# A change to a kernel

A Trainium2 kernel in Tile. Each change is traced through the code before it is run; then its result is given, and at the end why.

## The inputs

From the reference program:

~~~python
D_MODEL = 2048
BATCH = 1
SEQ = 1024
DEPTH = 1
DEC_BATCH = 8
DEC_SEQ = 8
PAST_LEN = 8192
PAGE_SIZE = 128
D_MIX = D_MODEL
W_A = D_MIX // 2
W_B = D_MIX - W_A
N_HEADS_A = 8
HB_A = W_A // N_HEADS_A
N_GROUPS_B = 16
CONV_A = 4
CONV_B = 31
LRU_C = 8.0
D_IN = 2 * W_A + 3 * W_B
EPS = 1e-6
kernel_name = "hymba_style_rglru_conformer_conv_step"
_drawn_inputs = setup_inputs
def setup_inputs(seed: int = 0) -> dict:
    key = jax.random.key(seed)
    ks = jax.random.split(key, 24)
    f = jnp.float32
    nrm = lambda k, s, sc: jax.random.normal(k, s, f) * sc
    a_base = jax.random.uniform(ks[12], (DEPTH, W_A), f, 0.9, 0.999)
    return {
        "x_prompt": nrm(ks[0], (BATCH, SEQ, D_MODEL), 1.0),
        "x_sample": nrm(ks[1], (DEC_BATCH, DEC_SEQ, D_MODEL), 1.0),
        "state_lru_h": nrm(ks[2], (DEPTH, DEC_BATCH, W_A), 0.5),
        "state_lru_conv": nrm(ks[3], (DEPTH, DEC_BATCH, CONV_A - 1, W_A), 0.5),
        "state_glu_conv": nrm(ks[4], (DEPTH, DEC_BATCH, CONV_B - 1, W_B), 0.5),
        "norm_gain": 1.0 + nrm(ks[5], (DEPTH, D_MODEL), 0.02),
        "w_in": nrm(ks[6], (DEPTH, D_MODEL, D_IN), D_MODEL ** -0.5),
        "conv_a_w": nrm(ks[7], (DEPTH, CONV_A, W_A), CONV_A ** -0.5),
        "conv_a_b": nrm(ks[8], (DEPTH, W_A), 0.01),
        "gate_a_w": nrm(ks[9], (DEPTH, N_HEADS_A, HB_A, HB_A), HB_A ** -0.5),
        "gate_a_b": nrm(ks[10], (DEPTH, W_A), 0.01),
        "gate_x_w": nrm(ks[11], (DEPTH, N_HEADS_A, HB_A, HB_A), HB_A ** -0.5),
        "gate_x_b": nrm(ks[13], (DEPTH, W_A), 0.01),
        "lru_param": jnp.log(a_base) - jnp.log1p(-a_base),
        "conv_b_w": nrm(ks[14], (DEPTH, CONV_B, W_B), CONV_B ** -0.5),
        "conv_b_b": nrm(ks[15], (DEPTH, W_B), 0.01),
        "ln_b_gain": 1.0 + nrm(ks[16], (DEPTH, W_B), 0.02),
        "ln_b_bias": nrm(ks[17], (DEPTH, W_B), 0.01),
        "w_out": nrm(ks[18], (DEPTH, D_MIX, D_MODEL), D_MIX ** -0.5),
        "final_gain": 1.0 + nrm(ks[19], (D_MODEL,), 0.02),
    }
def setup_inputs(seed=0):
    import zlib
    import numpy as np
    out = dict(_drawn_inputs(seed))
    spreads = {}
    factors = {'gate_a_b': 26.595,
     'gate_x_b': 8.0,
     'conv_b_b': 8.0,
     'ln_b_gain': 25.063,
     'ln_b_bias': 48.103,
     'final_gain': 8.463}
    for name, (base, spread) in spreads.items():
        noise = np.random.default_rng([zlib.crc32(name.encode()), seed]).standard_normal(out[name].shape)
        drawn = base * np.exp(spread * noise) if base else spread * noise
        out[name] = __import__('jax').numpy.asarray(drawn.astype(out[name].dtype))
    for name, factor in factors.items():
        out[name] = (out[name] * factor).astype(out[name].dtype)
    return out
~~~

## The kernel

This version passes the check below.

~~~python
from contextlib import ExitStack
import concourse.bass as bass
import concourse.tile as tile
from concourse import mybir
from concourse._compat import with_exitstack
F32 = mybir.dt.float32
F32R = mybir.dt.float32r
AF = mybir.ActivationFunctionType
ALU = mybir.AluOpType
PSUM = bass.MemoryType.PSUM
DRAM = bass.MemoryType.DRAM
P = 128
D = 2048
NK = D // P
W = 1024
NC = W // P
SEQ = 1024
DB = 8
DS = 8
NS = DB * DS
T = SEQ + NS
NT = SEQ // P + 1
CA = 4
CB = 31
G0 = 512
G1 = T - G0
LRU_C = 8.0
EPS = 1e-6
A_CONV = (0, 1, 3)
A_GATE = (2, 4, 6)
WARM = 8
URGENT = 200
LATER = 400
LN_AT = (0, 4, 6)
TAPS = {"xa": 3, "ga": 1, "gg": 2, "vb": 2}
C_BW = 0
C_BB = C_BW + CB
C_LG = C_BB + 1
C_LB = C_LG + 1
C_AW = C_LB + 1
C_AB = C_AW + CA
C_RB = C_AB + 1
C_XB = C_RB + 1
C_LP = C_XB + 1
NPAR = C_LP + 1
CHUNKS = ((0, 512, 0, 0), (512, 320, 1, 0), (832, 256, 1, 320))
ACH = ((0, 364), (364, 364), (728, 360))
US = (CB - 1) + SEQ
UW = CB - 1 + DS
AS = (CA - 1) + SEQ
AW = CA - 1 + DS
@with_exitstack
def hybrid_layer_kernel(
    ctx: ExitStack,
    tc: tile.TileContext,
    xT: bass.AP,
    x: bass.AP,
    w_in: bass.AP,
    w_out: bass.AP,
    gates: bass.AP,
    par: bass.AP,
    ngain: bass.AP,
    fgain: bass.AP,
    st_h: bass.AP,
    st_a: bass.AP,
    st_b: bass.AP,
    y: bass.AP,
    o_hp: bass.AP,
    o_ap: bass.AP,
    o_bp: bass.AP,
    o_hs: bass.AP,
    o_as: bass.AP,
    o_bs: bass.AP,
):
    nc = tc.nc
    V, S, G, PE = nc.vector, nc.scalar, nc.gpsimd, nc.tensor
    cp = ctx.enter_context(tc.tile_pool(name="cp", bufs=1))
    xp = ctx.enter_context(tc.tile_pool(name="xp", bufs=1))
    wp = ctx.enter_context(tc.tile_pool(name="wp", bufs=3))
    dp = ctx.enter_context(tc.tile_pool(name="dp", bufs=1, space=DRAM))
    ps = ctx.enter_context(tc.tile_pool(name="ps", bufs=8, space=PSUM))
    def bank(name):
        return ps.tile([P, 512], F32, tag="bank", name=name)
    ng = cp.tile([P, NK], F32, name="ng")
    eps = cp.tile([P, 1], F32, name="eps")
    prm = cp.tile([P, NC, NPAR], F32, name="prm")
    sta = cp.tile([P, NC, DB * (CA - 1)], F32, name="sta")
    sth = cp.tile([P, NC, DB], F32, name="sth")
    sp_p = cp.tile([P, NC], F32, name="sp_p")
    sp_n = cp.tile([P, NC], F32, name="sp_n")
    stat = tc.tile_pool(name="stat", bufs=1)
    sp = stat.__enter__()
    rstd = sp.tile([P, T], F32, name="rstd")
    ssx = sp.tile([P, 2 * NT], F32, name="ssx")
    ones = sp.tile([P, T], F32, tag="wmq", name="ones", bufs=2)[:, :P]
    nc.scalar.dma_start(ng, ngain)
    G.memset(eps, EPS)
    G.memset(ones, 1.0)
    warm = cp.tile([P, 1], F32, name="warm")
    S.copy(warm, eps)
    ones_r = cp.tile([P, P], F32R, name="ones_r")
    S.copy(ones_r, ones)
    wb = bank("warm")
    for _ in range(WARM):
        PE.matmul(wb[:, :P], ones, ones, start=True, stop=True)
    def refine(r, v, t):
        V.tensor_tensor(t, r, r, ALU.mult)
        V.tensor_tensor(t, t, v, ALU.mult)
        V.tensor_scalar(t, t, -0.5, 1.5, ALU.mult, ALU.add)
        V.tensor_tensor(r, r, t, ALU.mult)
    order = []
    for i in range(NC):
        order += [("gg", i, 24 + i), ("vb", i, 16 + i), ("xa", i, i), ("ga", i, 8 + i)]
    order += [("gb", i, 32 + i) for i in range(NC)]
    NQ = 4
    KQ = NK // NQ
    units = [[(n, 2 * u + kk) for n in (0, 1) for kk in (0, 1)] for u in range(NK // 2)]
    units += [[(n, q * KQ + kk) for kk in range(KQ)] for n in range(2, len(order)) for q in range(NQ)]
    wsplit = {}
    def split_unit(g, between=None):
        if g >= len(units):
            return
        raw = wp.tile([P, KQ * P], F32, tag="wr", name=f"wr{g}", bufs=2)
        run = []
        for m, (n, k) in enumerate(units[g]):
            if run and run[-1][0] == n:
                run[-1][3] = k + 1
            else:
                run.append([n, m, k, k + 1])
        hi = wp.tile([P, KQ * P], F32R, tag="wh", name=f"wh{g}")
        lo = wp.tile([P, KQ * P], F32R, tag="wl", name=f"wl{g}")
        wsplit[g] = (hi, lo)
        def split(sl):
            with tc.high_priority(URGENT):
                S.copy(hi[:, sl], raw[:, sl])
                V.tensor_sub(lo[:, sl], raw[:, sl], hi[:, sl].bitcast(F32))
        for n, m, k0, k1 in run:
            sl = slice(m * P, (m + k1 - k0) * P)
            nc.sync.dma_start(raw[:, sl], w_in[order[n][2], :, k0 * P : k1 * P])
            if between is not None:
                split(sl)
                between()
                between = None
            elif g == 0:
                split(sl)
        if g > 0:
            split(slice(0, KQ * P))
    xs_ = []
    xg_ = []
    head = tc.tile_pool(name="head", bufs=4, reuse_waits="tile")
    hp = head.__enter__()
    def load_x(k):
        raw = hp.tile([P, T], F32, tag="xraw", name=f"xraw{k}")
        if k == 0:
            split_unit(0, lambda: nc.sync.dma_start(raw[:, :G0], xT[k, :, :G0]))
            nc.sync.dma_start(raw[:, G0:], xT[k, :, G0:])
        else:
            nc.sync.dma_start(raw, xT[k])
        h0 = xp.tile([P, G0], F32R, tag=f"h{k}", name=f"xh{k}")
        l0 = xp.tile([P, G0], F32R, tag=f"l{k}", name=f"xl{k}")
        g1 = xp.tile([P, 2 * G1], F32R, tag=f"g{k}", name=f"xg{k}")
        h1, l1 = g1[:, :G1], g1[:, G1:]
        for o, n, hi, lo in ((0, G0, h0, l0), (G0, G1, h1, l1)):
            S.activation(hi, raw[:, o : o + n], AF.Copy, scale=ng[:, k : k + 1])
            V.scalar_tensor_tensor(
                lo, raw[:, o : o + n], ng[:, k : k + 1], hi.bitcast(F32), ALU.mult, ALU.subtract
            )
        xs_.append(((h0, h1), (l0, l1)))
        xg_.append(g1)
    def project_unit(g, pts):
        hi, lo = wsplit.pop(g)
        wide, part, rest = [], [], []
        for m, (n, k) in enumerate(units[g]):
            ks = slice(m * P, (m + 1) * P)
            first, last = k == 0, k == NK - 1
            xh, xl = xs_[k]
            for src, w_t, fl, ll in ((xh, hi, first, False), (xl, hi, False, False), (xh, lo, False, last)):
                for c, (t0, tn, gr, go) in enumerate(CHUNKS[:2]):
                    to = wide if c == 0 else part
                    to.append((w_t is lo, pts[n][c][:, :tn], w_t[:, ks], src[gr][:, go : go + tn], fl, ll))
            t0, tn, gr, go = CHUNKS[2]
            both = xg_[k].rearrange("p (s t) -> p s t", s=2)[:, :, go : go + tn]
            pt = pts[n][2]
            wide.append(
                (False, pt[:, : 2 * tn].rearrange("p (s t) -> p s t", s=2), hi[:, ks], both, first, False)
            )
            rest.append((True, pt[:, :tn], lo[:, ks], xh[gr][:, go : go + tn], False, last))
        for group in (wide, part, rest):
            for _, out, w, mv, fl, ll in sorted(group, key=lambda z: z[0]):
                PE.matmul(out, w, mv, start=fl, stop=ll)
    def join(pts):
        tn = CHUNKS[2][1]
        low = sp.tile([P, tn], F32, name="low", tag="low")
        S.copy(low, pts[2][:, tn : 2 * tn])
        V.tensor_tensor(pts[2][:, :tn], pts[2][:, :tn], low, ALU.add)
    yd = [dp.tile([P, T], F32, name=f"yd{k}") for k in range(NK)]
    cbd = [dp.tile([P, T], F32, name=f"cbd{i}") for i in range(NC)]
    AHEAD = 2
    bg = []
    def pump(cnt):
        for _ in range(min(cnt, len(bg))):
            with tc.high_priority(-LATER):
                bg.pop(0)()
    pts0 = {n: [bank(f"pp{n}_{c}") for c in range(3)] for n in (0, 1)}
    load_x(0)
    load_x(1)
    split_unit(1)
    NH = NK // 2
    for u in range(NH):
        if u < NH - 1:
            load_x(2 * u + 2)
            load_x(2 * u + 3)
        else:
            nc.sync.dma_start(prm, par)
            nc.sync.dma_start(sta, st_a)
            nc.sync.dma_start(sth, st_h)
        split_unit(u + AHEAD)
        project_unit(u, pts0)
    def project(n, after):
        pts = {n: [bank(f"pp{n}_{c}") for c in range(3)]}
        for q in range(NQ):
            g = NH + (n - 2) * NQ + q
            split_unit(g + AHEAD)
            project_unit(g, pts)
            for f in hooks.pop((n, q), ()):
                f()
            pump(after)
        join(pts[n])
        return pts[n]
    def softplus_consts():
        lp = prm[:, :, C_LP]
        e = cp.tile([P, NC], F32, name="sp_e")
        s = cp.tile([P, NC], F32, name="sp_s")
        s2 = cp.tile([P, NC], F32, name="sp_s2")
        V.tensor_scalar(e, lp, -1.0, None, ALU.mult)
        V.tensor_scalar(sp_n, e, 0.0, None, ALU.max)
        V.tensor_tensor(s, lp, e, ALU.min)
        S.activation(e, s, AF.Exp)
        V.tensor_scalar(s2, e, 2.0, None, ALU.add)
        V.reciprocal(s2, s2)
        V.tensor_tensor(s, e, s2, ALU.mult)
        V.tensor_tensor(s2, s, s, ALU.mult)
        V.tensor_scalar(e, s2, 1.0 / 17.0, 1.0 / 15.0, ALU.mult, ALU.add)
        for m in (13, 11, 9, 7, 5, 3):
            V.tensor_tensor(e, e, s2, ALU.mult)
            V.tensor_scalar(e, e, 1.0 / m, None, ALU.add)
        V.tensor_tensor(e, e, s2, ALU.mult)
        V.tensor_scalar(e, e, 1.0, None, ALU.add)
        V.tensor_tensor(e, e, s, ALU.mult)
        V.scalar_tensor_tensor(sp_p, e, 2.0, sp_n, ALU.mult, ALU.add)
        V.tensor_scalar(sp_n, sp_p, -LRU_C, None, ALU.mult)
        V.tensor_scalar(sp_p, sp_p, LRU_C, None, ALU.mult)
    hooks = {}
    squares = []
    def add_squares():
        for m, d in squares:
            S.activation(d, d, AF.Square, scale=float((m / (m + 1.0)) ** 0.5))
            V.tensor_add(wmq[1], wmq[1], d)
        squares.clear()
    def at(n, q, f):
        hooks.setdefault((n + q // NQ, q % NQ), []).append(f)
    def partition_sum(pt, src, c, name):
        t0, tn = ACH[c]
        hi, lo = tt(f"{name}h{c}", F32R), tt(f"{name}l{c}", F32R)
        S.copy(hi[:, :tn], src)
        V.tensor_sub(lo[:, :tn], src, hi[:, :tn].bitcast(F32))
        PE.matmul(pt[:, :tn], ones_r, hi[:, :tn], start=True, stop=False)
        PE.matmul(pt[:, :tn], ones_r, lo[:, :tn], start=False, stop=True)
    def square_x(n):
        t0, h = n // 2 * P, n % 2
        m = min(P, T - t0)
        if n % 4 < 2:
            xt = sp.tile([P, T], F32, tag="wmq", name=f"xt{n}", bufs=2)
        else:
            xt = full(*((("cb", f"xt{n}", 1), ("sg", f"xt{n}", 2))[n % 4 - 2]))
        if n < 2:
            G.tensor_copy(xt[:, :1], xs_[NK - 2 + n][0][0][:, :1].bitcast(F32))
        G.dma_start(xt[:m, : D // 2], x[t0 : t0 + m, h * (D // 2) : (h + 1) * (D // 2)])
        c = h * NT + n // 2
        S.activation(xt[:m, : D // 2], xt[:m, : D // 2], AF.Square, accum_out=ssx[:m, c : c + 1])
    def rms_stats():
        v, r, t = (sp.tile([P, NT], F32, name=f"rms{m}") for m in range(3))
        V.tensor_tensor(v, ssx[:, :NT], ssx[:, NT:], ALU.add)
        V.tensor_scalar(v, v, 1.0 / D, EPS, ALU.mult, ALU.add)
        S.activation(r, v, AF.Sqrt)
        V.reciprocal(r, r)
        refine(r, v, t)
        for n in range(0, NT, 2):
            t0 = n * P
            tn = min(2 * P, T - t0)
            c, o = divmod(t0, 512)
            nb = -(-tn // P)
            w = min(tn, P)
            dg, hi, lo = tt(f"dg{n}"), tt(f"dh{n}", F32R), tt(f"dl{n}", F32R)
            G.affine_select(
                out=dg[:, :tn].rearrange("p (b t) -> p b t", t=w),
                in_=r[:, n : n + nb].unsqueeze(2).to_broadcast([P, nb, w]),
                pattern=[[0, nb], [1, w]],
                base=0,
                channel_multiplier=-1,
                compare_op=ALU.is_equal,
                fill=0.0,
            )
            S.copy(hi[:, :tn], dg[:, :tn])
            V.tensor_sub(lo[:, :tn], dg[:, :tn], hi[:, :tn].bitcast(F32))
            pt = bank(f"rb{n}")
            PE.matmul(pt[:, :tn], ones_r, hi[:, :tn], start=True, stop=False)
            PE.matmul(pt[:, :tn], ones_r, lo[:, :tn], start=False, stop=True)
            S.copy(rstd[:, t0 : t0 + tn], pt[:, :tn])
    def full(tag, name, bufs):
        return ka.tile([P, T], F32, tag=tag, name=name, bufs=bufs)
    def tt(name, dt=F32):
        return kb.tile([P, 364], dt, tag="t", name=name, bufs=9)
    def col(c, i):
        return prm[:, i, c : c + 1]
    def scaled(sg, pts):
        for c, (t0, tn, _, _) in enumerate(CHUNKS):
            V.tensor_tensor(sg[:, t0 : t0 + tn], pts[c][:, :tn], rstd[:, t0 : t0 + tn], ALU.mult)
    def spans(dst, off, s0, sw):
        for c, (t0, tn, _, _) in enumerate(CHUNKS):
            pn = min(tn, SEQ - t0)
            yield c, slice(0, pn), slice(t0, t0 + pn), dst[:, off + t0 : off + t0 + pn], None
            if pn < tn:
                d = dst[:, s0 : s0 + DB * sw].rearrange("p (b s) -> p b s", s=sw)[:, :, off:]
                yield c, slice(pn, tn), slice(SEQ, T), d, DS
    def fold(ap, s):
        return ap if s is None else ap.rearrange("p (b s) -> p b s", s=s)
    def b_gate(sg):
        S.activation(sg, sg, AF.Sigmoid)
        V.tensor_tensor(sg, sg, rstd, ALU.mult)
    def u_buffer(i):
        u = kb.tile([P, US + DB * UW], F32, tag="u", name=f"u{i}")
        us = u[:, US:].rearrange("p (b s) -> p b s", s=UW)
        G.memset(u[:, : CB - 1], 0.0)
        G.dma_start(us[:, :, : CB - 1], st_b[i].rearrange("p (b s) -> p b s", s=CB - 1))
        return u, us
    def b_conv(i, u, us):
        G.dma_start(o_bp[i], u[:, SEQ : SEQ + CB - 1])
        G.dma_start(o_bs[i].rearrange("p (b s) -> p b s", s=CB - 1), us[:, :, DS:])
        cb = full("cb", f"cb{i}", 1)
        cs = cb[:, SEQ:].rearrange("p (b s) -> p b s", s=DS)
        def tap(j):
            w = col(C_BW + j, i)
            if j == 0:
                V.tensor_scalar(cb[:, :SEQ], u[:, :SEQ], w, col(C_BB, i), ALU.mult, ALU.add)
                V.tensor_scalar(cs, us[:, :, :DS], w, col(C_BB, i), ALU.mult, ALU.add)
            else:
                V.scalar_tensor_tensor(cb[:, :SEQ], u[:, j : j + SEQ], w, cb[:, :SEQ], ALU.mult, ALU.add)
                V.scalar_tensor_tensor(cs, us[:, :, j : j + DS], w, cs, ALU.mult, ALU.add)
        def stats():
            G.dma_start(cbd[i], cb)
            wm, wq = wmq
            if i == 0:
                S.copy(wm, cb)
                G.memset(wq, 0.0)
                return
            d = full("sg", f"wd{i}", 2)
            V.tensor_sub(d, cb, wm)
            V.scalar_tensor_tensor(wm, d, 1.0 / (i + 1), wm, ALU.mult, ALU.add)
            squares.append((i, d))
        for j in range(CB):
            bg.append(lambda j=j: tap(j))
        bg.append(stats)
        if i > 0:
            at(4 * i + 1, 5, add_squares)
    def a_half(n, i, pts):
        xa = kb.tile([P, AS + DB * AW], F32, tag="xa", name=f"xa{i}")
        xs = xa[:, AS:].rearrange("p (b s) -> p b s", s=AW)
        G.memset(xa[:, : CA - 1], 0.0)
        G.tensor_copy(xs[:, :, : CA - 1], sta[:, i].rearrange("p (b s) -> p b s", s=CA - 1))
        for c, cs, tk, d, s in spans(xa, CA - 1, AS, AW):
            V.tensor_tensor(d, fold(pts[c][:, cs], s), fold(rstd[:, tk], s), ALU.mult)
        G.dma_start(o_ap[i], xa[:, SEQ : SEQ + CA - 1])
        G.dma_start(o_as[i].rearrange("p (b s) -> p b s", s=CA - 1), xs[:, :, DS:])
        gw = kb.tile([P, 2 * P], F32, tag="gw", name=f"gw{i}")
        nc.sync.dma_start(gw, gates[i])
        gh = kb.tile([P, 2 * P], F32R, tag="gh", name=f"gh{i}")
        gl = kb.tile([P, 2 * P], F32R, tag="gl", name=f"gl{i}")
        S.copy(gh, gw)
        V.tensor_sub(gl, gw, gh.bitcast(F32))
        out = []
        hs_ = []
        def conv(c):
            t0, tn = ACH[c]
            xc = tt(f"xc{i}_{c}")
            pn = min(tn, SEQ - t0)
            parts = [(xc[:, :pn], lambda j: xa[:, t0 + j : t0 + j + pn])]
            if pn < tn:
                parts.append((fold(xc[:, pn:tn], DS), lambda j: xs[:, :, j : j + DS]))
            for o, src in parts:
                V.tensor_scalar(o, src(0), col(C_AW, i), col(C_AB, i), ALU.mult, ALU.add)
                for j in range(1, CA):
                    V.scalar_tensor_tensor(o, src(j), col(C_AW + j, i), o, ALU.mult, ALU.add)
            ch = tt(f"ch{i}_{c}", F32R)
            cl = tt(f"cl{i}_{c}", F32R)
            S.copy(ch[:, :tn], xc[:, :tn])
            V.tensor_sub(cl[:, :tn], xc[:, :tn], ch[:, :tn].bitcast(F32))
            out.append((xc, ch, cl))
        for c in range(len(ACH)):
            at(n + 1, A_CONV[c], lambda c=c: conv(c))
            at(n + 1, A_GATE[c], lambda c=c: a_chunk(i, out[c], gh, gl, c, hs_))
    def a_chunk(i, xcs, gh, gl, c, hs_):
        t0, tn = ACH[c]
        xc, ch, cl = xcs
        pn = min(tn, SEQ - t0)
        pr, px = bank(f"pr{i}_{c}"), bank(f"px{i}_{c}")
        for pt, o in ((pr, 0), (px, P)):
            PE.matmul(pt[:, :tn], gh[:, o : o + P], ch[:, :tn], start=True, stop=False)
            PE.matmul(pt[:, :tn], gh[:, o : o + P], cl[:, :tn], start=False, stop=False)
            PE.matmul(pt[:, :tn], gl[:, o : o + P], ch[:, :tn], start=False, stop=True)
        r, ig, a, q, h = (tt(f"{nm}{i}_{c}") for nm in ("r", "ig", "a", "q", "h"))
        S.activation(r[:, :tn], pr[:, :tn], AF.Sigmoid, bias=col(C_RB, i))
        S.activation(ig[:, :tn], px[:, :tn], AF.Sigmoid, bias=col(C_XB, i))
        S.activation(a[:, :tn], r[:, :tn], AF.Exp, scale=sp_n[:, i : i + 1])
        S.activation(r[:, :tn], r[:, :tn], AF.Tanh, scale=sp_p[:, i : i + 1])
        S.activation(q[:, :tn], a[:, :tn], AF.Square)
        V.scalar_tensor_tensor(q[:, :tn], q[:, :tn], 1.0, r[:, :tn], ALU.add, ALU.mult)
        S.activation(q[:, :tn], q[:, :tn], AF.Sqrt)
        V.tensor_tensor(ig[:, :tn], ig[:, :tn], xc[:, :tn], ALU.mult)
        V.tensor_tensor(ig[:, :tn], ig[:, :tn], q[:, :tn], ALU.mult)
        if pn < tn:
            a0 = fold(a[:, pn:tn], DS)[:, :, 0]
            b0 = fold(ig[:, pn:tn], DS)[:, :, 0]
            ah = kb.tile([P, DB], F32, tag="ah", name=f"ah{i}")
            V.tensor_tensor(ah, a0, sth[:, i], ALU.mult)
            V.tensor_tensor(b0, b0, ah, ALU.add)
            V.memset(a0, 0.0)
        V.tensor_tensor_scan(
            h[:, :tn], a[:, :tn], ig[:, :tn], 0.0 if c == 0 else hs_[-1], ALU.mult, ALU.add
        )
        hs_.append(h[:, tn - 1 : tn])
        if pn < tn:
            G.dma_start(o_hp[i], h[:, pn - 1 : pn])
            hs = kb.tile([P, DB], F32, tag="hs", name=f"hs{i}")
            G.tensor_copy(hs, fold(h[:, pn:tn], DS)[:, :, DS - 1])
            G.dma_start(o_hs[i], hs)
        hb[i, c] = h
        if (i, c) in ready:
            ready.pop((i, c))()
    hb = {}
    ready = {}
    def a_out(n, i, pts):
        sg = full("sg", f"sga{i}", 2)
        scaled(sg, pts)
        S.activation(sg, sg, AF.Silu)
        def gated(c):
            t0, tn = ACH[c]
            V.tensor_tensor(sg[:, t0 : t0 + tn], hb.pop((i, c))[:, :tn], sg[:, t0 : t0 + tn], ALU.mult)
            if c == len(ACH) - 1:
                G.dma_start(yd[i], sg)
        for c in range(len(ACH)):
            if (i, c) in hb:
                gated(c)
            else:
                ready[i, c] = lambda c=c: gated(c)
    head.__exit__(None, None, None)
    wka = tc.tile_pool(name="wka", bufs=1, reuse_waits="tile")
    ka = wka.__enter__()
    wkb = tc.tile_pool(name="wkb", bufs=1, reuse_waits="tile")
    kb = wkb.__enter__()
    sg = full("sg", "sg0", 2)
    u, us = u_buffer(0)
    with tc.high_priority(LATER):
        join(pts0[0])
        join(pts0[1])
        for c, (t0, tn, _, _) in enumerate(CHUNKS):
            S.copy(sg[:, t0 : t0 + tn], pts0[0][c][:, :tn])
        for c, cs, tk, d, s in spans(u, CB - 1, US, UW):
            S.copy(d, fold(pts0[1][c][:, cs], s))
    def first_b():
        V.tensor_tensor(sg, sg, rstd, ALU.mult)
        b_gate(sg)
        for c, cs, tk, d, s in spans(u, CB - 1, US, UW):
            V.tensor_tensor(d, d, fold(sg[:, tk], s), ALU.mult)
        b_conv(0, u, us)
    G.memset(ssx, 1.0)
    for n in range(2 * NT):
        at(2, n // 4, lambda n=n: square_x(n))
    at(2, 4, rms_stats)
    wmq = []
    at(2, 4, lambda: wmq.extend(sp.tile([P, T], F32, tag="wmq", name=f"wmq{m}", bufs=2) for m in range(2)))
    at(2, 2, softplus_consts)
    at(2, 6, first_b)
    conv = None
    for n, (kind, i, ct) in enumerate(order):
        if kind == "gb":
            break
        if n < 2:
            continue
        pts = project(n, TAPS[kind] if i < NC - 1 else 4)
        if kind == "gg":
            sg = full("sg", f"sg{i}", 2)
            scaled(sg, pts)
            b_gate(sg)
        elif kind == "vb":
            pump(len(bg))
            u, us = u_buffer(i)
            for c, cs, tk, d, s in spans(u, CB - 1, US, UW):
                V.tensor_tensor(d, fold(pts[c][:, cs], s), fold(sg[:, tk], s), ALU.mult)
            b_conv(i, u, us)
        elif n == 2:
            at(n, 5, lambda n=n, i=i, pts=pts: a_half(n + 1, i, pts))
        elif kind == "xa":
            a_half(n, i, pts)
        else:
            a_out(n, i, pts)
    wm, wq = wmq
    def ln_mean():
        for c, (t0, tn) in enumerate(ACH):
            sl = slice(t0, t0 + tn)
            pt = bank(f"lm{c}")
            partition_sum(pt, wm[:, sl], c, "lm")
            d = tt(f"ld{c}")
            V.tensor_scalar(pt[:, :tn], pt[:, :tn], 1.0 / P, None, ALU.mult)
            V.tensor_tensor(d[:, :tn], wm[:, sl], pt[:, :tn], ALU.subtract)
            V.tensor_copy(wm[:, sl], pt[:, :tn])
            S.activation(d[:, :tn], d[:, :tn], AF.Square, scale=float(NC) ** 0.5)
            V.tensor_tensor(wq[:, sl], d[:, :tn], wq[:, sl], ALU.add)
    def ln_rstd():
        for c, (t0, tn) in enumerate(ACH):
            sl = slice(t0, t0 + tn)
            pv = bank(f"lv{c}")
            partition_sum(pv, wq[:, sl], c, "lv")
            v, t = tt(f"lw{c}"), tt(f"lt{c}")
            V.tensor_scalar(v[:, :tn], pv[:, :tn], 1.0 / W, EPS, ALU.mult, ALU.add)
            S.activation(wq[:, sl], v[:, :tn], AF.Sqrt)
            V.reciprocal(wq[:, sl], wq[:, sl])
            refine(wq[:, sl], v[:, :tn], t[:, :tn])
    def finish_b(i, sg):
        cb = full("cb", f"cr{i}", 1) if i % 2 else kb.tile([P, T], F32, tag="u", name=f"cr{i}")
        nc.sync.dma_start(cb, cbd[i])
        V.tensor_sub(cb, cb, wm)
        V.tensor_tensor(cb, cb, wq, ALU.mult)
        S.activation(cb, cb, AF.Silu, scale=col(C_LG, i), bias=col(C_LB, i))
        V.tensor_tensor(sg, sg, cb, ALU.mult)
        G.dma_start(yd[NC + i], sg)
    for n in range(4 * NC, 5 * NC):
        i = n - 4 * NC
        if i == 1:
            at(n, LN_AT[0], lambda: pump(len(bg)))
            at(n, LN_AT[0], add_squares)
            at(n, LN_AT[0], ln_mean)
            at(n, LN_AT[1], ln_rstd)
            at(n, LN_AT[2], lambda sg=sg0: finish_b(0, sg))
        if i > 1:
            at(n, LN_AT[2] - NQ, lambda i=i, sg=sg: finish_b(i - 1, sg))
        pts = project(n, 8)
        sg = full("sg", f"sgb{i}", 2)
        if i == 0:
            sg0 = sg
        scaled(sg, pts)
        S.activation(sg, sg, AF.Silu)
    finish_b(NC - 1, sg)
    wkb.__exit__(None, None, None)
    wka.__exit__(None, None, None)
    stat.__exit__(None, None, None)
    oa = ctx.enter_context(tc.tile_pool(name="oa", bufs=1, reuse_waits="tile"))
    ob = ctx.enter_context(tc.tile_pool(name="ob", bufs=1, reuse_waits="tile"))
    NB = D // 512
    groups = [[(t, P) for t in range(0, G0, P)], [(t, P) for t in range(G0, SEQ, P)] + [(SEQ, NS)]]
    ys = [[None] * NK, [None] * NK]
    def load_y(g, k):
        o, n = ((0, G0), (G0, G1))[g]
        raw = ob.tile([P, G1], F32, tag="yr", name=f"yr{g}_{k}", bufs=3)
        nc.sync.dma_start(raw[:, :n], yd[k][:, o : o + n])
        if g == 0:
            hi = xp.tile([P, G0], F32R, tag=f"h{k}", name=f"yh{k}")
            lo = xp.tile([P, G0], F32R, tag=f"l{k}", name=f"yl{k}")
            S.copy(hi, raw[:, :n])
            V.tensor_sub(lo, raw[:, :n], hi.bitcast(F32))
            ys[0][k] = {t: (hi[:, t : t + P], lo[:, t : t + P]) for t, _ in groups[0]}
            return
        yt = xp.tile([P, 2 * G1], F32R, tag=f"g{k}", name=f"yg{k}")
        for c0, m, h0, l0 in ((0, G0, 0, G0), (G0, NS, 2 * G0, 2 * G0 + NS)):
            hi, lo = yt[:, h0 : h0 + m], yt[:, l0 : l0 + m]
            S.copy(hi, raw[:, c0 : c0 + m])
            V.tensor_sub(lo, raw[:, c0 : c0 + m], hi.bitcast(F32))
        ys[1][k] = {
            t: (yt[:, t - G0 : t - G0 + P], yt[:, t : t + P]) for t, _ in groups[1][:-1]
        }
        ys[1][k][SEQ] = (yt[:, 2 * G0 :], None)
    steps = [(g, j, k) for g in range(2) for j in range(NB) for k in range(NK)]
    last0 = len(steps) - NK
    osplit = {}
    xtags = [f"{a}{k}" for a in "hl" for k in range(NK)]
    nz = (len(groups[1]) - 1) * NB
    spare = []
    fg = {}
    def raw_slot(s, g, j, k):
        if g == 0:
            tg = f"g{k}" if j < NB - 1 or k < NK // 2 else f"h{k - NK // 2}"
            return xp.tile([P, 512], F32, tag=tg, name=f"or{s}")
        if j < NB - 2:
            return xp.tile([P, 512], F32, tag=f"l{k}", name=f"or{s}")
        if s >= last0 and s % 2:
            return ob.tile([P, 512], F32, tag="yr", name=f"or{s}", bufs=3)
        return wp.tile([P, 512], F32, tag="wr", name=f"or{s}", bufs=2)
    def split_out(s):
        if s >= len(steps) or s in osplit:
            return
        g, j, k = steps[s]
        raw = raw_slot(s, g, j, k)
        nc.sync.dma_start(raw, w_out[k * P : (k + 1) * P, j * 512 : (j + 1) * 512])
        if s == last0:
            spare.extend(xp.tile([P, 512], F32R, tag=tg, name=f"w{tg}") for tg in xtags[nz:])
            for n in range(len(groups[0]) - 1):
                big = oa.tile([P, D], F32R, tag=f"z{n}", name=f"wz{n}")
                spare.extend(big[:, m * 512 : (m + 1) * 512] for m in range(NB))
        if s >= last0 and spare:
            hi, lo = spare.pop(0), spare.pop(0)
        else:
            hi = wp.tile([P, 512], F32R, tag="wh", name=f"oh{s}")
            lo = wp.tile([P, 512], F32R, tag="wl", name=f"ol{s}")
        with tc.high_priority(URGENT):
            S.copy(hi, raw)
            V.tensor_sub(lo, raw, hi.bitcast(F32))
        osplit[s] = (hi, lo)
    zt = {}
    ssq = {}
    def multiply(s, t, pt, cols=slice(0, 512)):
        g, j, k = steps[s]
        hi, lo = (w[:, cols] for w in osplit[s])
        yh, yl = ys[g][k][t]
        PE.matmul(pt, yh, hi, start=k == 0, stop=False)
        PE.matmul(pt, yh, lo, start=False, stop=k == NK - 1 and yl is None)
        if yl is not None:
            PE.matmul(pt, yl, hi, start=False, stop=k == NK - 1)
    def z_block(g, n, j):
        t, tn = groups[g][n]
        if g == 0 or tn < P:
            if j == 0:
                tg = n if g == 0 else len(groups[0]) - 1
                zt[t] = oa.tile([P, D], F32, tag=f"z{tg}", name=f"z{t}")
            return zt[t][:tn, j * 512 : (j + 1) * 512]
        if j == 0:
            zt[t] = []
        zt[t].append(xp.tile([P, 512], F32, tag=xtags[n * NB + j], name=f"z{t}_{j}"))
        return zt[t][j]
    def residual(g, j, n, pt, z, c0=0, cn=512, m=None):
        t, tn = groups[g][n]
        m = j if m is None else m
        js = slice(j * 512 + c0, j * 512 + c0 + cn)
        xr = ob.tile([P, 512], F32, tag="xr", name=f"xr{t}_{j}_{c0}", bufs=2)
        xr = xr[:tn, :cn]
        z = z[:, c0 : c0 + cn]
        nc.sync.dma_start(xr, x[t : t + tn, js])
        if m == 0:
            ssq[t] = ob.tile([P, NB + 1], F32, tag="ssq", name=f"ssq{t}", bufs=6)
        if tn < P:
            S.copy(z, pt[tn : 2 * tn])
            V.tensor_tensor(xr, xr, z, ALU.add)
        V.tensor_tensor(z, pt[:tn], xr, ALU.add)
        S.activation(xr, z, AF.Square, accum_out=ssq[t][:tn, m : m + 1])
        if js.stop < D:
            V.tensor_tensor(z, z, fg[0][:tn, js], ALU.mult)
            return None
        return lambda: V.tensor_tensor(z, z, fg[0][:tn, js], ALU.mult)
    def finish(g, n, parts, queue, last):
        t, tn = groups[g][n]
        v, r, w = (ob.tile([P, 1], F32, tag=f"r{m}", name=f"r{m}_{t}", bufs=2) for m in range(3))
        v, r, w = v[:tn], r[:tn], w[:tn]
        V.tensor_reduce(v, ssq[t][:tn, : parts - 1], mybir.AxisListType.X, ALU.add)
        V.tensor_scalar(v, v, 1.0 / D, EPS, ALU.mult, ALU.add)
        V.scalar_tensor_tensor(v, ssq[t][:tn, parts - 1 : parts], 1.0 / D, v, ALU.mult, ALU.add)
        S.activation(r, v, AF.Sqrt)
        last()
        V.reciprocal(r, r)
        V.scalar_tensor_tensor(w, r, r, v, ALU.mult, ALU.mult)
        V.tensor_scalar(w, w, -0.5, 1.5, ALU.mult, ALU.add)
        V.tensor_tensor(w, w, r, ALU.mult)
        z = zt.pop(t)
        if isinstance(z, list):
            for j in range(NB):
                if j % 2:
                    S.activation(z[j], z[j], AF.Copy, scale=w)
                else:
                    V.tensor_scalar(z[j], z[j], w, None, ALU.mult)
                queue.dma_start(y[t : t + tn, j * 512 : (j + 1) * 512], z[j])
            return
        h = D * 3 // 8
        S.activation(z[:tn, :h], z[:tn, :h], AF.Copy, scale=w)
        V.tensor_scalar(z[:tn, h:], z[:tn, h:], w, None, ALU.mult)
        queue.dma_start(y[t : t + tn, h:], z[:tn, h:])
        queue.dma_start(y[t : t + tn, :h], z[:tn, :h])
    for s in range(AHEAD):
        split_out(s)
    for s, (g, j, k) in enumerate(steps[:last0]):
        if k == 0:
            pts = [bank(f"po{g}_{j}_{n}") for n in range(len(groups[g]))]
        split_out(s + AHEAD)
        if g == 0 and j == 0:
            load_y(0, k)
        if g == 0 and j == NB - 1:
            load_y(1, (k + NK // 2) % NK)
        if s == NK // 2:
            fg[0] = ob.tile([P, D], F32, name="fg")
            nc.sync.dma_start(fg[0], fgain.partition_broadcast(P))
        if g == 1 and j == NB - 2:
            split_out(last0 + k)
        for n, (t, tn) in enumerate(groups[g]):
            multiply(s, t, pts[n])
        osplit.pop(s)
        if k == NK - 1:
            for n in range(len(groups[g])):
                last = residual(g, j, n, pts[n], z_block(g, n, j))
                if g == 0 and j == NB - 1:
                    finish(g, n, NB, G, last)
    for n, (t, tn) in enumerate(groups[1]):
        z = z_block(1, n, NB - 1)
        widths = ((0, 512),) if tn == P else ((0, 256), (256, 256))
        for m, (c0, cn) in enumerate(widths):
            pt = bank(f"pz{n}_{m}")
            for k in range(NK):
                multiply(last0 + k, t, pt[:, :cn], slice(c0, c0 + cn))
            last = residual(1, NB - 1, n, pt[:, :cn], z, c0, cn, NB - 1 + m)
        finish(1, n, NB - 1 + len(widths), nc.sync, last)
def kernel(**inputs):
    import numpy as _np
    import concourse.bacc as _bacc
    import concourse.tile as _tile
    from concourse import mybir as _mybir
    from concourse.bass_utils import run_bass_kernel_spmd as _run
    inp = {k: _np.asarray(v) for k, v in inputs.items()}
    def cm(a):
        a = a.reshape(-1, NC, P)
        return a.transpose(1, 2, 0)
    xall = _np.concatenate([inp["x_prompt"].reshape(SEQ, D), inp["x_sample"].reshape(NS, D)], 0)
    par = _np.concatenate(
        [
            cm(inp[k][0])
            for k in (
                "conv_b_w", "conv_b_b", "ln_b_gain", "ln_b_bias", "conv_a_w", "conv_a_b",
                "gate_a_b", "gate_x_b", "lru_param",
            )
        ],
        2,
    )
    arrs = {
        "xT": xall.T.reshape(NK, P, T),
        "x": xall,
        "w_in": inp["w_in"][0].reshape(NK, P, 5 * NC, P).transpose(2, 1, 0, 3).reshape(5 * NC, P, D),
        "w_out": inp["w_out"][0],
        "gates": _np.concatenate([inp["gate_a_w"][0], inp["gate_x_w"][0]], 2),
        "par": par.transpose(1, 0, 2),
        "ngain": inp["norm_gain"][0].reshape(NK, P).T,
        "fgain": inp["final_gain"],
        "st_h": cm(inp["state_lru_h"][0]).transpose(1, 0, 2),
        "st_a": cm(inp["state_lru_conv"][0]).transpose(1, 0, 2),
        "st_b": cm(inp["state_glu_conv"][0]),
    }
    outs = [
        ("y", (T, D)),
        ("o_hp", (NC, P, 1)),
        ("o_ap", (NC, P, CA - 1)),
        ("o_bp", (NC, P, CB - 1)),
        ("o_hs", (NC, P, DB)),
        ("o_as", (NC, P, DB * (CA - 1))),
        ("o_bs", (NC, P, DB * (CB - 1))),
    ]
    nc = _bacc.Bacc("TRN2", target_bir_lowering=False, num_devices=1)
    feed, args = {}, []
    for name, a in arrs.items():
        a = _np.ascontiguousarray(a)
        feed[f"in_{name}_dram"] = a
        args.append(
            nc.dram_tensor(f"in_{name}_dram", a.shape, _mybir.dt.from_np(a.dtype), kind="ExternalInput").ap()
        )
    for name, shape in outs:
        args.append(nc.dram_tensor(f"out_{name}_dram", shape, F32, kind="ExternalOutput").ap())
    with _tile.TileContext(nc) as tc:
        hybrid_layer_kernel(tc, *args)
    r = _run(nc, [feed], core_ids=[0])
    o = {name: _np.asarray(r.results[0][f"out_{name}_dram"]) for name, _ in outs}
    def tm(a, rows):
        return _np.ascontiguousarray(a.transpose(2, 0, 1)).reshape((1,) + rows + (W,))
    return (
        o["y"][:SEQ].reshape(1, SEQ, D),
        o["y"][SEQ:].reshape(DB, DS, D),
        tm(o["o_hp"], (1,)),
        tm(o["o_ap"], (1, CA - 1)),
        tm(o["o_bp"], (1, CB - 1)),
        tm(o["o_hs"], (DB,)),
        tm(o["o_as"], (DB, CA - 1)),
        tm(o["o_bs"], (DB, CB - 1)),
    )
~~~

## The check

Each version is built for the chip and then run in the instruction-level simulator with its race detector on. The run must end, and the outputs must be finite and agree with the reference within bounds. A version can fail by a data race, a semaphore race, a deadlock, NaN or inf, wrong values, a read of memory that it has not written, or a refusal by the build. The simulator fills memory that was never written with NaN and refuses most reads of bytes that still belong to an earlier tile. Tile gives a tile its slot at its first write; tiles of one tag take their slots in the order in which the code first writes them, while other ready work may be reordered; a deadlock over slots is found when the kernel is built. The race detector takes semaphore waits and drains, with what follows from them, as order. Queue order serves between TensorE's matmuls and transposes, except in the row-tile case below; on another engine it does not order a compute instruction's write after an earlier compute instruction's read, whatever the distance. It also counts as data races, when nothing orders them, two engines on one PSUM bank and 32-partition quadrant, reads included; two matmuls from different row tiles of one tiling mode into one bank and quadrant; and two Pool instructions in which different Q7 cores both read or both write the same 16 partitions, the cores being counted from each operand's start partition. A wait on an engine's compute instruction covers its earlier compute instructions. Most reads of SBUF or PSUM bytes last written under another tensor's name are refused, padding included.

## Change 1, to the kernel above

~~~diff
--- before.py
+++ after.py
@@ -26,12 +26,12 @@
 G1 = T - G0
 LRU_C = 8.0
 EPS = 1e-6
-A_CONV = (0, 1, 3)
-A_GATE = (2, 4, 6)
+A_CONV = (0, 1, 4)
+A_GATE = (3, 5, 7)
 WARM = 8
 URGENT = 200
 LATER = 400
-LN_AT = (0, 4, 6)
+LN_AT = (0, 1, 3, 5, 7)
 TAPS = {"xa": 3, "ga": 1, "gg": 2, "vb": 2}
 C_BW = 0
 C_BB = C_BW + CB
@@ -169,8 +169,15 @@
         xg_.append(g1)
     def project_unit(g, pts):
         hi, lo = wsplit.pop(g)
-        wide, part, rest = [], [], []
-        for m, (n, k) in enumerate(units[g]):
+        blocks = list(enumerate(units[g]))
+        if g == 0:
+            for k in (0, 1):
+                project_blocks([b for b in blocks if b[1][1] == k], hi, lo, pts)
+        else:
+            project_blocks(blocks, hi, lo, pts)
+    def project_blocks(blocks, hi, lo, pts):
+        wide, side, part, rest = [], [], [], []
+        for m, (n, k) in blocks:
             ks = slice(m * P, (m + 1) * P)
             first, last = k == 0, k == NK - 1
             xh, xl = xs_[k]
@@ -181,11 +188,11 @@
             t0, tn, gr, go = CHUNKS[2]
             both = xg_[k].rearrange("p (s t) -> p s t", s=2)[:, :, go : go + tn]
             pt = pts[n][2]
-            wide.append(
+            (side if k == 0 else wide).append(
                 (False, pt[:, : 2 * tn].rearrange("p (s t) -> p s t", s=2), hi[:, ks], both, first, False)
             )
             rest.append((True, pt[:, :tn], lo[:, ks], xh[gr][:, go : go + tn], False, last))
-        for group in (wide, part, rest):
+        for group in (wide, side, part, rest):
             for _, out, w, mv, fl, ll in sorted(group, key=lambda z: z[0]):
                 PE.matmul(out, w, mv, start=fl, stop=ll)
     def join(pts):
@@ -253,26 +260,35 @@
     hooks = {}
     squares = []
     def add_squares():
-        for m, d in squares:
+        for m, d, sl in squares:
             S.activation(d, d, AF.Square, scale=float((m / (m + 1.0)) ** 0.5))
-            V.tensor_add(wmq[1], wmq[1], d)
+            V.tensor_add(wmq[1][:, sl], wmq[1][:, sl], d)
         squares.clear()
     def at(n, q, f):
         hooks.setdefault((n + q // NQ, q % NQ), []).append(f)
-    def partition_sum(pt, src, c, name):
-        t0, tn = ACH[c]
-        hi, lo = tt(f"{name}h{c}", F32R), tt(f"{name}l{c}", F32R)
-        S.copy(hi[:, :tn], src)
-        V.tensor_sub(lo[:, :tn], src, hi[:, :tn].bitcast(F32))
-        PE.matmul(pt[:, :tn], ones_r, hi[:, :tn], start=True, stop=False)
-        PE.matmul(pt[:, :tn], ones_r, lo[:, :tn], start=False, stop=True)
+    def parts(src, name):
+        out = []
+        for c, (t0, tn) in enumerate(ACH):
+            sl = slice(t0, t0 + tn)
+            hi, lo = tt(f"{name}h{c}", F32R)[:, :tn], tt(f"{name}l{c}", F32R)[:, :tn]
+            S.copy(hi, src[:, sl])
+            V.tensor_sub(lo, src[:, sl], hi.bitcast(F32))
+            out.append((hi, lo))
+        return out
+    def partition_sum(pt, part):
+        tn = part[0].shape[-1]
+        PE.matmul(pt[:, :tn], ones_r, part[0], start=True, stop=False)
+        PE.matmul(pt[:, :tn], ones_r, part[1], start=False, stop=True)
     def square_x(n):
         t0, h = n // 2 * P, n % 2
         m = min(P, T - t0)
-        if n % 4 < 2:
+        m5 = n % 5
+        if m5 < 2:
             xt = sp.tile([P, T], F32, tag="wmq", name=f"xt{n}", bufs=2)
+        elif m5 < 4:
+            xt = full(*((("cb", f"xt{n}", 1), ("sg", f"xt{n}", 2))[m5 - 2]))
         else:
-            xt = full(*((("cb", f"xt{n}", 1), ("sg", f"xt{n}", 2))[n % 4 - 2]))
+            xt = kb.tile([P, AS + DB * AW], F32, tag="xa", name=f"xt{n}")
         if n < 2:
             G.tensor_copy(xt[:, :1], xs_[NK - 2 + n][0][0][:, :1].bitcast(F32))
         G.dma_start(xt[:m, : D // 2], x[t0 : t0 + m, h * (D // 2) : (h + 1) * (D // 2)])
@@ -285,15 +301,14 @@
         S.activation(r, v, AF.Sqrt)
         V.reciprocal(r, r)
         refine(r, v, t)
-        for n in range(0, NT, 2):
-            t0 = n * P
+        dg = full("cb", "dg", 1)
+        dh, dl = (sp.tile([P, T], F32R, tag="wmq", name=f"d{m}", bufs=2) for m in "hl")
+        for t0 in range(0, T, 2 * P):
             tn = min(2 * P, T - t0)
-            c, o = divmod(t0, 512)
-            nb = -(-tn // P)
-            w = min(tn, P)
-            dg, hi, lo = tt(f"dg{n}"), tt(f"dh{n}", F32R), tt(f"dl{n}", F32R)
+            n, nb, w = t0 // P, -(-tn // P), min(tn, P)
+            sl = slice(t0, t0 + tn)
             G.affine_select(
-                out=dg[:, :tn].rearrange("p (b t) -> p b t", t=w),
+                out=dg[:, sl].rearrange("p (b t) -> p b t", t=w),
                 in_=r[:, n : n + nb].unsqueeze(2).to_broadcast([P, nb, w]),
                 pattern=[[0, nb], [1, w]],
                 base=0,
@@ -301,12 +316,20 @@
                 compare_op=ALU.is_equal,
                 fill=0.0,
             )
-            S.copy(hi[:, :tn], dg[:, :tn])
-            V.tensor_sub(lo[:, :tn], dg[:, :tn], hi[:, :tn].bitcast(F32))
-            pt = bank(f"rb{n}")
-            PE.matmul(pt[:, :tn], ones_r, hi[:, :tn], start=True, stop=False)
-            PE.matmul(pt[:, :tn], ones_r, lo[:, :tn], start=False, stop=True)
-            S.copy(rstd[:, t0 : t0 + tn], pt[:, :tn])
+            S.copy(dh[:, sl], dg[:, sl])
+            V.tensor_sub(dl[:, sl], dg[:, sl], dh[:, sl].bitcast(F32))
+        diag.extend((dh, dl))
+    diag = []
+    def rms_row():
+        dh, dl = diag
+        for t0 in range(0, T, 512):
+            tn = min(512, T - t0)
+            sl = slice(t0, t0 + tn)
+            pt = bank(f"rb{t0}")
+            PE.matmul(pt[:, :tn], ones_r, dh[:, sl], start=True, stop=False)
+            PE.matmul(pt[:, :tn], ones_r, dl[:, sl], start=False, stop=True)
+            S.copy(rstd[:, sl], pt[:, :tn])
+        wmq.extend(sp.tile([P, T], F32, tag="wmq", name=f"wmq{m}", bufs=2) for m in range(2))
     def full(tag, name, bufs):
         return ka.tile([P, T], F32, tag=tag, name=name, bufs=bufs)
     def tt(name, dt=F32):
@@ -354,10 +377,12 @@
                 S.copy(wm, cb)
                 G.memset(wq, 0.0)
                 return
-            d = full("sg", f"wd{i}", 2)
-            V.tensor_sub(d, cb, wm)
-            V.scalar_tensor_tensor(wm, d, 1.0 / (i + 1), wm, ALU.mult, ALU.add)
-            squares.append((i, d))
+            for c, (t0, tn) in enumerate(ACH):
+                sl = slice(t0, t0 + tn)
+                d = tt(f"wd{i}_{c}")[:, :tn]
+                V.tensor_sub(d, cb[:, sl], wm[:, sl])
+                V.scalar_tensor_tensor(wm[:, sl], d, 1.0 / (i + 1), wm[:, sl], ALU.mult, ALU.add)
+                squares.append((i, d, sl))
         for j in range(CB):
             bg.append(lambda j=j: tap(j))
         bg.append(stats)
@@ -475,12 +500,12 @@
         b_conv(0, u, us)
     G.memset(ssx, 1.0)
     for n in range(2 * NT):
-        at(2, n // 4, lambda n=n: square_x(n))
+        at(2, n // 5, lambda n=n: square_x(n))
     at(2, 4, rms_stats)
     wmq = []
-    at(2, 4, lambda: wmq.extend(sp.tile([P, T], F32, tag="wmq", name=f"wmq{m}", bufs=2) for m in range(2)))
+    at(2, 6, rms_row)
     at(2, 2, softplus_consts)
-    at(2, 6, first_b)
+    at(2, 7, first_b)
     conv = None
     for n, (kind, i, ct) in enumerate(order):
         if kind == "gb":
@@ -499,17 +524,20 @@
                 V.tensor_tensor(d, fold(pts[c][:, cs], s), fold(sg[:, tk], s), ALU.mult)
             b_conv(i, u, us)
         elif n == 2:
-            at(n, 5, lambda n=n, i=i, pts=pts: a_half(n + 1, i, pts))
+            at(n, 6, lambda n=n, i=i, pts=pts: a_half(n + 1, i, pts))
         elif kind == "xa":
             a_half(n, i, pts)
         else:
             a_out(n, i, pts)
     wm, wq = wmq
+    lnp = {}
+    def ln_parts(name, src):
+        lnp[name] = parts(src, name)
     def ln_mean():
         for c, (t0, tn) in enumerate(ACH):
             sl = slice(t0, t0 + tn)
             pt = bank(f"lm{c}")
-            partition_sum(pt, wm[:, sl], c, "lm")
+            partition_sum(pt, lnp["lm"][c])
             d = tt(f"ld{c}")
             V.tensor_scalar(pt[:, :tn], pt[:, :tn], 1.0 / P, None, ALU.mult)
             V.tensor_tensor(d[:, :tn], wm[:, sl], pt[:, :tn], ALU.subtract)
@@ -520,7 +548,7 @@
         for c, (t0, tn) in enumerate(ACH):
             sl = slice(t0, t0 + tn)
             pv = bank(f"lv{c}")
-            partition_sum(pv, wq[:, sl], c, "lv")
+            partition_sum(pv, lnp["lv"][c])
             v, t = tt(f"lw{c}"), tt(f"lt{c}")
             V.tensor_scalar(v[:, :tn], pv[:, :tn], 1.0 / W, EPS, ALU.mult, ALU.add)
             S.activation(wq[:, sl], v[:, :tn], AF.Sqrt)
@@ -539,11 +567,13 @@
         if i == 1:
             at(n, LN_AT[0], lambda: pump(len(bg)))
             at(n, LN_AT[0], add_squares)
-            at(n, LN_AT[0], ln_mean)
-            at(n, LN_AT[1], ln_rstd)
-            at(n, LN_AT[2], lambda sg=sg0: finish_b(0, sg))
+            at(n, LN_AT[0], lambda: ln_parts("lm", wm))
+            at(n, LN_AT[1], ln_mean)
+            at(n, LN_AT[2], lambda: ln_parts("lv", wq))
+            at(n, LN_AT[3], ln_rstd)
+            at(n, LN_AT[4], lambda sg=sg0: finish_b(0, sg))
         if i > 1:
-            at(n, LN_AT[2] - NQ, lambda i=i, sg=sg: finish_b(i - 1, sg))
+            at(n, LN_AT[4] - NQ, lambda i=i, sg=sg: finish_b(i - 1, sg))
         pts = project(n, 8)
         sg = full("sg", f"sgb{i}", 2)
         if i == 0:
~~~

### Trace

1. Hunks in order.
 - `A_CONV`, `A_GATE`, `LN_AT`: hook positions; tag "t" lifetimes.
 - `project_unit` / `project_blocks`: splits unit 0 by k; new list `side` for chunk 2 at k == 0; banks `pts[n][0..2]`.
 - `add_squares`: squares now carry slices.
 - `parts` / `partition_sum`: six "t" tiles stay alive between hooks.
 - `square_x`: rotation over five, adding tag "xa".
 - `rms_stats` / `rms_row`: `dg` in tag "cb", `dh`/`dl` in "wmq", banks `rb0`, `rb512`, `rb1024`.
 - `stats`: `wd` moves from "sg" to three "t" tiles.
 - Hook table: `rms_row` at (3,2), `first_b` at (3,3), `a_half` for i = 0 at (3,2).
 - LN hooks: five positions instead of three.

2. Projection, unit 0. `units[0]` is (0,0),(0,1),(1,0),(1,1). With g == 0, the first call takes m = 0 and 2 (k = 0) and the second m = 1 and 3 (k = 1). `m` comes from the full enumeration, so the weight columns remain right. In the first call, `wide` has chunk 0 (hi·xh with start, hi·xl, then lo·xh), `side` has chunk 2 with start, `part` has chunk 1 and `rest` has lo·xh on chunk 2. Each bank is opened by its start matmul before anything else lands there. The k = 1 call follows on the same queue. Units 1 to 7 have no k = 0 block, so `side` is empty there. The first two projections are right.

3. Projection, units with n >= 2. `units += [[(n, q * KQ + kk) for kk in range(KQ)] ...]` with KQ = 4, so unit 8 (n = 2, q = 0) holds k = 0, 1, 2, 3 of one n. It takes the `else` branch: one `project_blocks` call on all four blocks. Does the chunk 2 start matmul still come first in its bank?
 The lists by hand, for bank `pts[2][2]`:
 - k = 0: `first` is True; `(side if k == 0 else wide)` puts the 512-column `both` matmul, start=True, in `side`.
 - k = 1, 2, 3: `first` is False; the `both` matmul goes into `wide` with start=False.
 The issue loop is `for group in (wide, side, part, rest)`. The sort by `w_t is lo` within `wide` leaves the three chunk 2 entries (key False) in it. So k = 1, 2 and 3 write bank `pp2_2` with start=False, and the start=True matmul of k = 0 comes after them, on the same 512 columns.

4. What the late start does. The Trainium skill's PSUM page says a first_mm matmul clears the written bits of its bank and overwrites its output with its own product rather than adding. It also says PSUM writes land in issue order on TensorE. So the hi·xh and hi·xl products of k = 1, 2, 3 are gone once the k = 0 matmul runs. `rest` then adds lo·xh for k = 0 to 3, and q = 1 to 3 add k = 4 to 15. Could anything add the lost products back? `rest` uses only `lo`, and `join` only sums the two halves of the bank. Nothing does.
 Chunk 2 is tokens 832 to 1087. For every projected block n = 2 to 39, those tokens lack 3 of 16 contraction blocks, that is 384 of 2048 products per element. Chunks 0 and 1 are intact: their k = 0 hi·xh entry is first in the stable sort.

5. What the early start=False matmuls touch. At q = 0 the tile `pp2_2` has not been opened, and the bank can carry bits from an earlier tile. With a bit set, the matmul adds onto stale contents; with it clear, it overwrites. Either way the later start overwrites all 512 columns, so the stale data does not survive. Could the accumulate itself be refused as a read of another tile's bytes? The destination is the output operand of the matmul; whether the simulator checks that internal add for ownership is not shown in the printed lines. This remains a second possibility. NaN does not survive the overwrite.

6. Size of the error. `o_ap` takes the last three prompt tokens of `xa` and `o_as` the sample tokens; both come from chunk 2 of the xa projections times `rstd`. Products missing from 3/16 of the contraction give a relative error near 0.4 in random terms. The values are finite, since gates, scans and norms take finite inputs.

7. Order of `rstd`. `rms_row` is registered on (3,2) before the loop; `a_half` joins the same key after `project(2)`, so it comes later in the list. `first_b` runs at (3,3). `rstd` is written by `S.copy(rstd[:, sl], ...)` for 0:512, 512:1024 and 1024:1088 before all its readers. Closed.

8. `dg`, `dh`, `dl`. Steps of 256 give t0 = 0, 256, 512, 768, 1024; the last has tn = 64, n = 8, nb = 1, w = 64. All 1088 columns are written before `rms_row` reads them. `dg` takes the "cb" slot after `xt17` and before `cb0`; `dh`/`dl` take the two "wmq" slots after `xt15` and `xt16`, and `wmq0`/`wmq1` follow them. Banks in `rms_row`: pp2 three, pp3 three, two others cycle through three `rb` tiles, each freed by its own copy. Closed.

9. `square_x`. n runs 0 to 17 over n//5 = 0..3, so hooks (2,0) to (2,3) precede `rms_stats` at (3,0). The "xa" tile has 1027 + 88 = 1115 columns, enough for 1024. Its last use, n = 14, precedes `xa0`. Closed.

10. Tag "t", nine slots. For i = 7, b_conv's 32 background items go out four per unit over n = 30 and 31, so `stats` runs at (31,3) and its three `wd` tiles live until `add_squares` at (33,0). Conv2 at (32,0) then has wd three, xc1, ch1, cl1, h0, xc2, ch2: nine, and cl2 wants a tenth. Is this a cycle? The gate1 matmuls that free ch1 and cl1 take only banks; the squares that free `wd` take only `wq`. Neither depends on cl2, so ready work frees slots. No cycle.

11. LN. lm parts six plus one `ld` at a time fit nine; `ln_parts("lv", wq)` at (33,3) follows the `wq` adds of `ln_mean` at (33,1), and `ln_rstd` at (34,1) follows it. `finish_b(0)` and `finish_b(1)` at (34,3) precede the third "sgb" tile. Closed.

12. Weighing. The late start on chunk 2 from n = 2 on is certain on every schedule, because it lies in TensorE program order into one bank. The likely result is finite but wrong values for tokens 832 and above. A refusal of the accumulate onto a stale bank is the less likely first sign, and a slot deadlock in tag "t" is less likely still.

Verdict before the run: it gives wrong values (chance of passing: 3 in 100).

### Result

The version read memory that it had not written, or went out of bounds.

~~~text
RuntimeError: Attempt to read data for psum tensor pp2_2_632 (id: 10) accessed memory that's potentially conflicting with
  - warm_89 (line 83, id: 1)
~~~

## Trying a fix

Step 3 found the fault and step 5 this symptom: `pp2_2_632` is chunk 2's bank for n = 2, reached first by k = 1 with start=False, so the accumulate reads bytes of `warm_89`. Only unit 0, with n below 2, may defer that start.

~~~diff
--- before.py
+++ after.py
@@ -189,5 +189,5 @@
             both = xg_[k].rearrange("p (s t) -> p s t", s=2)[:, :, go : go + tn]
             pt = pts[n][2]
-            (side if k == 0 else wide).append(
+            (side if k == 0 and n < 2 else wide).append(
                 (False, pt[:, : 2 * tn].rearrange("p (s t) -> p s t", s=2), hi[:, ks], both, first, False)
             )
~~~

For n >= 2 the k = 0 start returns to `wide`, ahead of k = 1 to 3 under the stable sort; unit 0 keeps `side`. No tile is added. The build had already found no slot deadlock, and only queue order within one unit per n moves. What remains is a race or wrong values later, in the new `rstd`, square or LN hooks, which the early stop hid; these hooks read as ordered. Chance of passing: 88 in 100.

The patched version passed the check.

The run confirms the patch: the check passes; the patched version was not run on a chip. It cures the fault, since the start comes first again in bank `pts[n][2]` for each n from 2 on. It gives up the deferral of that start there and keeps it in unit 0. The printed lines show no second place to mend. The other hunks passed only together, so none is proven alone.

## Why change 1 failed

A matmul with start=False adds to what its bank holds where the written bits are set, so there the simulator counts it as a read; the check refuses bytes last written under another tensor's name. The start of an accumulation must be issued ahead of the group's other matmuls in its bank, since a late start also overwrites what they wrote in its columns. Before the change the k = 0 matmul on chunk 2 was the first chunk 2 entry of `wide`, and the sort, being stable, kept it there.

On a chip the late start would, by the Trainium skill's PSUM page, overwrite the hi·xh and hi·xl sums of k = 1, 2 and 3, giving wrong values for tokens 832 to 1087 (not run).

The trace in hindsight. The cause was found in steps 3 and 4; the first symptom was misjudged. Step 5 says "whether the simulator checks that internal add for ownership is not shown in the printed lines", and step 12 ranks the refusal below wrong values. The check text states that a read of bytes last written under another tensor's name is refused, and the Trainium skill's PSUM page says a matmul without first_mm adds where the bit is set, which needs the old contents. The warm-up matmuls had set the bits of columns 0 to 127, and the output of the `both` matmul, `pt[:, : 2 * tn]`, starts at column 0. The refusal comes before any output is compared.

Step 10's finding of no cycle over tag "t" holds: the patched version has the same nine slots and hooks. The nine tiles at its gate1 peak are `h0`, `xc1`, `xc2`, `ch2`, `cl2`, `r`, `ig`, `a` and `q`.

To carry over. When matmuls of one accumulation bank are regrouped, list their issue order for every shape of unit, including those with several k, and check that the start matmul is first; an earlier one without start adds to the bank's previous contents where the bits are set, which the simulator counts as a read, and the late start then overwrites its product in the columns that it writes.
